# A change to a kernel

A Trainium2 kernel in raw Bass. Each change is traced through the code before it is run; then its result is given, and at the end why.

## The inputs

From the reference program:

~~~python
D_MODEL = 1024
BATCH = 1
SEQ = 1024
DEPTH = 1
CHUNK = 64
Q_BLOCK = 128
HEAD_DIM = 64
N_HEADS_FOX = 8
N_HEADS_DSA = 8
IDX_HEADS = 8
IDX_DIM = 64
TOPK_MAX = 256
ROPE_THETA = 10000.0
N_GROUPS = 4
EXPERTS_PER_GROUP = 8
N_EXPERTS = N_GROUPS * EXPERTS_PER_GROUP
TOP_K_INNER = 2
D_EXPERT = 512
EPS = 1e-6
W_FOX = N_HEADS_FOX * HEAD_DIM
W_DSA = N_HEADS_DSA * HEAD_DIM
IN_SPLITS = (W_FOX, W_FOX, W_FOX, N_HEADS_FOX,
             W_DSA, HEAD_DIM, HEAD_DIM,
             IDX_HEADS * IDX_DIM, IDX_DIM, IDX_HEADS,
             D_MODEL, D_MODEL)
IN_COLS = 3 * W_FOX + N_HEADS_FOX + W_DSA + 2 * HEAD_DIM + IDX_HEADS * IDX_DIM + IDX_DIM + IDX_HEADS + 2 * D_MODEL
POOL_WINDOWS = (2, 4, 8, 16)
POOL_GROUPS = len(POOL_WINDOWS)
POOL_WIDTH = D_MODEL // 2
POOL_GROUP_DIM = POOL_WIDTH // POOL_GROUPS
RNN_WIDTH = D_MODEL
RNN_HEADS = 16
RNN_HEAD_DIM = RNN_WIDTH // RNN_HEADS
RNN_CONV = 4
LRU_C = 8.0
D_FF = 3 * D_MODEL
FFN_CONV = 3
PLE_DIM = 256
N_BRANCH = 2
def setup_inputs(seed=0):
    out = dict(first_inputs(seed))
    for name, value in second_inputs(seed + 1).items():
        if name != "x":
            out[name + "_2"] = value
    return out
def setup_inputs(seed=0):
    import zlib
    import numpy as np
    out = dict(_drawn_inputs(seed))
    spreads = {}
    factors = {'norm1_g': 4.293,
     'b_gate': 8.0,
     'qn_fox': 8.0,
     'kn_fox': 8.0,
     'qn_dsa': 8.0,
     'kn_dsa': 8.0,
     'router_b_grp': 33.189,
     'router_b_exp': 30.842,
     'b_rg_gates_2': 21.748,
     'ffn_conv_b_2': 5.176,
     'g_ple_gate_2': 8.0,
     'g_ple_post_2': 3.818,
     'norm2_g': 3.838,
     'g_mix_pre_2': 2.877,
     'g_mix_post_2': 3.319,
     'pool_scale_2': 3.786,
     'g_ffn_post_2': 3.512}
    for name, (base, spread) in spreads.items():
        noise = np.random.default_rng([zlib.crc32(name.encode()), seed]).standard_normal(out[name].shape)
        drawn = base * np.exp(spread * noise) if base else spread * noise
        out[name] = __import__('jax').numpy.asarray(drawn.astype(out[name].dtype))
    for name, factor in factors.items():
        out[name] = (out[name] * factor).astype(out[name].dtype)
    return out
~~~

## The kernel

This version passes the check below. Parts that the changes do not touch are left out, as marked.

~~~python
from contextlib import ExitStack
import numpy as np
import concourse.bass as bass
from concourse import mybir
F32 = mybir.dt.float32
F32R = mybir.dt.float32r
BF16 = mybir.dt.bfloat16
I32 = mybir.dt.int32
ACT = mybir.ActivationFunctionType
ALU = mybir.AluOpType
AX = mybir.AxisListType
ds = bass.ds
P = 128
D = 1024
T = 1024
KD = D // P
NB = T // P
HALF = 512
HD = 64
NH = 8
TOPK = 256
EPS = 1e-6
SCALE = HD ** -0.5
# ... lines 24 to 54 left out
VECTORS = [
    [("ada_b", 48), ("norm1_g", 8), ("norm2_g", 8), ("b_gate", 16), ("g_mix_pre_2", 8),
# ... lines 57 to 62 left out
VROWS = [sum(n for _, n in t) for t in VECTORS]
# ... lines 64 to 71 left out
ITEMS = [("iq", 4), ("keys", 1), ("dviwfl", 1), ("gates", 16), ("fv", 4), ("qkd", 12), ("proj", 16), ("wout", 8),
         ("pool", 4), ("rx", 8), ("g2", 16), ("rg", 8), ("mix", 16), ("wo", 8),
         ("ffn0", 24), ("ffn1", 24), ("ffn2", 24), ("plep", 2), ("pleg", 8)]
N0 = {}
_at = 0
for _name, _n in ITEMS:
    N0[_name] = _at
    _at += _n
# ... lines 80 to 85 stand in the diff
    return ap.rearrange(f"{' '.join(names)} -> ({' '.join(names)})")
def program(nc, A, out):
    alloc = nc.alloc_sbuf_tensor_at
    sems, suffix = {}, ""
    def S(name):
        if name not in sems:
            sems[name] = nc.alloc_semaphore(name=name + suffix)
        return sems[name]
# ... lines 94 to 102 left out
    o_b = place(98304)
    o_bh, o_bl, o_c = o_b, o_b + 32768, o_b + 65536
# ... lines 105 to 108 left out
    Ah = alloc("Ah", [P, KD, T], F32R, offset=o_ah)
    Al = alloc("Al", [P, KD, T], F32R, offset=o_al)
# ... lines 111 to 113 left out
    TT = alloc("TT", [P, 4, T], F32, offset=o_t)
    def small(name, shape, dt=F32):
        n = int(np.prod(shape[1:])) * (2 if dt == BF16 else 4)
        return alloc(name, shape, dt, offset=place((n + 31) // 32 * 32))
    ident = small("ident", [P, P])
# ... lines 119 to 125 left out
    MOD = small("MOD", [P, 48])
# ... lines 127 to 129 left out
    eps = small("eps", [P, 1])
    bs = small("bs", [P, 10, 8])
    att = small("att", [P, 4, 4])
    gq = small("gq", [P, 13])
    one = small("one", [P, 1])
    small_end = at
    def vec(name, j=0, n=1):
        return VEC[:, VCOL[name] + j:VCOL[name] + j + n]
# ... lines 138 to 150 left out
    trig = alloc("trig", [P, 4, T], F32, offset=o_b + 71936)
    QKD = alloc("QKD", [P, 12, T], F32, offset=o_b)
    IQ = alloc("IQ", [P, 4, T], F32, offset=o_b + 32768)
    KX = alloc("KX", [P, T], F32, offset=o_b + 49152)
    V = alloc("V", [P, NB, 512], F32, offset=o_b + 53248)
    DV = alloc("DV", [P, NB, HD], F32, offset=o_b + 69632)
    SCW = [(b + 1) * P for b in range(NB)]
    SCO = [sum(SCW[:b]) for b in range(NB)]
    SC = alloc("SC", [P, sum(SCW)], F32, offset=o_b + 71680)
    SQ = alloc("SQ", [P, 2, T], F32, offset=o_b + 90112)
    E = alloc("E", [P, 8, T], F32, offset=o_b)
    nF = alloc("nF", [NH, T], F32, offset=o_b + 8192)
    FZ = alloc("FZ", [P, 6, NB, NH], F32, offset=o_b + 16384)
    incl = alloc("incl", [P, P], F32, offset=o_b + 16384 + 2048)
    junk = alloc("junk", [P, T], BF16, offset=o_b + 28672)
    junk_act = alloc("junk_act", [P, T], BF16, offset=o_b + 30720)
# ... lines 167 to 172 stand in the diff
    o_rw = o_t + 12288
    rw = alloc("rw", [P, KD, 36], F32, offset=o_rw)
# ... lines 175 to 178 left out
    SHROW = alloc("SHROW", [P, D], F32, offset=o_b + 45056)
    R = lambda name, shape, off, dt=F32: alloc(name, shape, dt, offset=o_b + 49152 + off)
# ... lines 181 to 251 left out
    acc = [nc.alloc_psum_tensor(f"acc{i}", [P, T], F32) for i in range(2)]
    XX = nc.alloc_psum_tensor("XX", [P, T], F32)
    X = [XX[:, i * HALF:(i + 1) * HALF] for i in range(2)]
    Y = nc.alloc_psum_tensor("Y", [P, T], F32)
# ... lines 256 to 273 left out
    WOUT = A["w_out"][0].rearrange("(k p) n -> p k n", p=P)
# ... lines 275 to 307 left out
    def load(sp, n, r, src, k=KD, m=P, first=False, part=0):
        if not first:
            sp.wait_ge(w_lo, n - 1)
        sp.dma_start(wraw[:, r, 0:k, part:part + m], src).then_inc(w_land[r], 16)
    def load_run(sp, n0, n, src_of, k=KD):
# ... lines 313 to 315 left out
    def split(pool, n, r, land, k=KD, m=P, first=False, hi=whi, lo=wlo):
        ch = chain(pool, "pool")
# ... lines 318 to 322 left out
        pool.tensor_tensor(lo[:, r, 0:k, 0:m], wraw[:, r, 0:k, 0:m], hi[:, r, 0:k, 0:m].bitcast(F32),
                           ALU.subtract).then_inc(w_lo, 1)
    def split_run(pool, n0, n, k=KD):
        ch = chain(pool, "pool")
# ... lines 327 to 352 left out
    def ada_rows(dve, ch, total, rows, k, to=None, first=0):
# ... lines 354 to 358 left out
    def ada_columns(pe, total, cols, n):
# ... lines 360 to 362 left out
        last.then_inc(S("ada_cols"), 1)
    @block.gpsimd
    def _(pool):
        ch = chain(pool, "pool")
# ... lines 367 to 374 left out
        ch(pool.affine_select(out=causb[:], in_=causb[:], compare_op=ALU.is_ge, fill=NEG, base=0,
                              pattern=[[-1, P]], channel_multiplier=1))
        ch(pool.affine_select(out=strict[:], in_=strict[:], compare_op=ALU.is_gt, fill=0.0, base=0,
                              pattern=[[1, P]], channel_multiplier=-1))
        pool.sem_inc(S("setup"), 1)
    @block.sync
    def _(sp):
# ... lines 382 to 389 left out
        for t, tile in enumerate(VECTORS):
            for name, n in tile:
# ... lines 392 to 397 left out
                else:
                    src = flat(A[name])
                    sp.dma_start(vlate[r0:r0 + n, t, :], src.rearrange("(j p) -> j p", p=P)).then_inc(S("vec_in"), 16)
# ... lines 401 to 405 left out
    def _(pe):
        pe.wait_ge(S("setup"), 1)
        pe.wait_ge(S("c_in"), 48)
        pe.transpose(Y[:, HALF:HALF + EARLY_VEC], early[0:EARLY_VEC, :], ident[0:EARLY_VEC, 0:EARLY_VEC])
        pe.transpose(Y[:, 0:KD], crow[0:KD, :], ident[0:KD, 0:KD]).then_inc(S("setup"), 1)
        for b in range(NB):
            pe.wait_ge(S(f"block_in{b}"), 16)
        for m in range(KD):
# ... lines 414 to 416 left out
            for b in range(NB):
                last = pe.transpose(acc[m % 2][:, b * P:(b + 1) * P], xrows[:, b, m * P:(m + 1) * P], ident[:])
# ... lines 419 to 421 left out
        for b in range(NB):
            last = pe.matmul(Y[:, b * P:(b + 1) * P], rootb[:, b, :], ident[:], start=True, stop=True)
        last.then_inc(S("n1_spread"), 1)
        for r in range(2):
            pe.wait_ge(acc_free[r], KD // 2)
        pe.wait_ge(S("ada_sum"), 1)
# ... lines 428 to 445 stand in the diff
        act.dma_start(crow[0:KD, :], flat(A["c"]).rearrange("(j p) -> j p", p=P)).then_inc(S("c_in"), 16)
        for name, n in VECTORS[0][:2]:
# ... lines 448 to 450 left out
        ch(act.activation(cact[:, 0, :], Y[:, 0:KD], ACT.Sigmoid))
        act.sem_inc(S("setup"), 1)
        act.preload_act_table_set("natural_log_exp_and_others")
        for b in range(NB):
            act.wait_ge(S(f"block_in{b}"), 16)
            ch(act.activation(xsq[:], xrows[:, b, :], ACT.Square, accum_out=bs[:, 0, b:b + 1]))
        ch(act.activation(bs[:, 1, :], bs[:, 0, :], ACT.Ln, scale=1.0 / D, bias=eps[:]))
        ch(act.activation(bs[:, 1, :], bs[:, 1, :], ACT.Exp, scale=-0.5))
        act.sem_inc(S("n1_root"), 1)
        for m in range(KD):
            act.wait_ge(S("xT_ps"), m + 1)
            ch(act.activation(C[:, m, :], acc[m % 2][:], ACT.Copy))
# ... lines 463 to 465 left out
    def _(dve):
        ch = chain(dve, "dve")
        dve.wait_ge(S("setup"), 3)
        ch(dve.tensor_tensor(cact[:, 1, :], cact[:, 0, :], Y[:, 0:KD], ALU.mult))
        ch(dve.tensor_copy(VEC[:, 0:EARLY_VEC], Y[:, HALF:HALF + EARLY_VEC]))
        ch(dve.tensor_scalar(bs[:, 4, :], vec("ada_b", 8, 8), 1.0, None, ALU.add))
        dve.sem_inc(S("setup"), 1)
        def rows(q, k):
            dve.wait_ge(S(f"ada_land{k}" if q else f"m_land{k}"), 16)
            end = k == SUMMED[q][-1]
            ada_rows(dve, ch, XX[:], adaraw[q][:, k, :], k, TT[:, 2 + q, :] if end else None, SUMMED[q][0])
# ... lines 477 to 492 left out
        dve.wait_ge(S("ada_cols"), 1)
# ... lines 494 to 498 left out
    def mean_square(tag, src, tmp, wait, summed=0):
# ... lines 500 to 531 left out
        ch = chain(act, "act")
        act.wait_ge(S(mean_done[0]), mean_done[1])
        ch(act.activation(r, Y[:], ACT.Ln, bias=eps[:]))
        ch(act.activation(r, r, ACT.Exp, scale=-0.5))
        act.sem_inc(S(tag + "_root"), 1)
    def newton_step(dve, ch, tag, r, t, to=None):
# ... lines 538 to 556 left out
    def mean_half(pe, h, squares, first, last, done):
        pe.matmul(Y[:, tokens(h)], meanD[:], squares[:, tokens(h)], start=first, stop=last).then_inc(done, 1)
    def root_half(act, tag, r, h, mean, done="_mean"):
        ch = chain(act, "act")
# ... lines 561 to 570 left out
    def high_half(act, tag, m, h, gain):
        act.activation(Ah[:, m, tokens(h)], C[:, m, tokens(h)], ACT.Copy, scale=gain(m)).then_inc(S(tag + "_hi"), 1)
    def low_half(dve, tag, m, h, gain):
        dve.wait_ge(S(tag + "_hi"), KD * h + m + 1)
        dve.scalar_tensor_tensor(Al[:, m, tokens(h)], C[:, m, tokens(h)], gain(m), Ah[:, m, tokens(h)].bitcast(F32),
                                 ALU.mult, ALU.subtract).then_inc(S(tag + "_lo"), 1)
    def split_rows(tag, m, act=None, dve=None, gain=None):
        if act is not None:
            act.activation(Ah[:, m, :], C[:, m, :], ACT.Copy, scale=gain(m)).then_inc(S(tag + "_hi"), 1)
# ... lines 580 to 583 left out
    def normed(tag, src, rstd, gain, shift, dh, dl, wait, keep=False):
        @block.vector
        def _(dve):
            ch = chain(dve, "dve")
            def scale(m):
                ch(dve.scalar_tensor_tensor(src[:, m, :], src[:, m, :], gain(m), rstd, ALU.mult, ALU.mult))
                dve.sem_inc(S(tag + "_scaled"), 1)
            def low(m):
                dve.wait_ge(S(tag + "_hi"), m + 1)
                if shift is None or keep:
                    low_part = dve.tensor_tensor(dl[:, m, :], src[:, m, :], dh[:, m, :].bitcast(F32), ALU.subtract)
                else:
                    low_part = dve.scalar_tensor_tensor(dl[:, m, :], src[:, m, :], shift(m), dh[:, m, :].bitcast(F32),
                                                        ALU.add, ALU.subtract)
                low_part.then_inc(S(tag + "_lo"), 1)
            wait(dve)
            scale(0)
            scale(1)
            for m in range(KD):
                if m + 2 < KD:
                    scale(m + 2)
                low(m)
        @block.scalar
        def _(act):
            for m in range(KD):
                act.wait_ge(S(tag + "_scaled"), m + 1)
                if keep:
                    chain(act, "act")(act.activation(src[:, m, :], src[:, m, :], ACT.Identity, bias=shift(m)))
                if shift is None or keep:
                    high_part = act.activation(dh[:, m, :], src[:, m, :], ACT.Copy)
                else:
                    high_part = act.activation(dh[:, m, :], src[:, m, :], ACT.Identity, bias=shift(m))
                high_part.then_inc(S(tag + "_hi"), 1)
    @block.vector
    def _(dve):
        ch = chain(dve, "dve")
        def scale(m):
            dve.scalar_tensor_tensor(scaled[:, m, :], C[:, m, :], gm[:, 0, m:m + 1], Y[:], ALU.mult, ALU.mult)\
# ... lines 622 to 635 stand in the diff
            dve.scalar_tensor_tensor(Al[:, m, :], scaled[:, m, :], MOD[:, m:m + 1], Ah[:, m, :].bitcast(F32),
                                     ALU.add, ALU.subtract).then_inc(S("n1_lo"), 1)
    @block.scalar
# ... lines 639 to 645 stand in the diff
        ch(dve.tensor_tensor(tmp, x, TT[:, 0, :], ALU.mult))
        ch(dve.tensor_tensor(swapped, swapped, TT[:, 1, :], ALU.mult))
        ch(dve.tensor_tensor(x, tmp, swapped, ALU.add))
    def swap_halves(act, dst, src, done):
        for q in range(4):
            act.dma_start(dst[32 * q:32 * q + 32, :], src[32 * (q ^ 1):32 * (q ^ 1) + 32, :]).then_inc(done, 16)
# ... lines 652 to 655 left out
    row = lambda t, j: t[:, ds(j, 1), :].rearrange("p a n -> p (a n)")
    half = lambda h: slice(HD * (h % 2), HD * (h % 2) + HD)
# ... lines 658 to 663 stand in the diff
    for _g, (_j, _b, _c, _w) in enumerate(dot_pairs):
        for _e in range(2):
# ... lines 666 to 672 left out
    def _(sp):
        for n in (2, 3):
            load(sp, n, n % 2, W1[:, :, C_IQ + n * P:C_IQ + (n + 1) * P])
        load(sp, 4, 0, W1[:, :, C_IK:C_IK + HD], m=HD)
        load(sp, 4, 0, W1[:, :, C_DK:C_DK + HD], m=HD, part=HD, first=True)
        load(sp, 5, 1, W1[:, :, C_DV:C_DV + HD], m=HD)
        load(sp, 5, 1, W1[:, :, C_IW:C_IW + 8], m=8, part=HD, first=True)
        load(sp, 5, 1, W1[:, :, C_FL:C_FL + 8], m=8, part=HD + 8, first=True)
# ... lines 681 to 683 left out
        for j in range(16):
            load(sp, G0 + j, j % 2, W1[:, :, C_G + j * P:C_G + (j + 1) * P])
            if j == 3:
                sp.wait_ge(S("k_norm"), 4)
                swap_halves(sp, E[:, 7, :], KX[:], S("k_swapped"))
            if j >= 4:
                gate_out(j - 4)
        for j in range(4):
            load(sp, V0 + j, j % 2, W1[:, :, C_FV + j * P:C_FV + (j + 1) * P])
# ... lines 693 to 709 left out
    def _(pe):
# ... lines 711 to 714 left out
        def mean_of(src, bank, done):
            for h in range(2):
                last = pe.matmul(bank[:, h * HALF:(h + 1) * HALF], meanH[:], src[:, h * HALF:(h + 1) * HALF],
                                 start=True, stop=True)
            last.then_inc(S(done), 1)
# ... lines 720 to 731 left out
        def between(n, k):
# ... lines 733 to 742 left out
            if n == G0 + 5 and k == 3:
                pe.wait_ge(S("lf_done"), 1)
                pe.wait_ge(S("dots_free0"), len(dot_pairs))
                for b in range(NB):
                    o = Y[0:NH, b * P:(b + 1) * P]
# ... lines 748 to 751 left out
            if V0 < n <= V0 + 4 and k == 2:
# ... lines 753 to 758 left out
                rows_of(E[:, 4 + j % 2, :], P, "v_turned")
            if Q0 < n and k == 3:
                q_mean(n - Q0 - 1)
        def q_mean(j):
            pe.wait_ge(S("q_sq"), j + 1)
            if j == 0:
                pe.wait_ge(S("v_rows"), 5)
# ... lines 766 to 773 stand in the diff
        for j in range(KD):
            pe.wait_ge(S("n1_lo"), j + 1)
            for r in range(2):
                for h in range(2):
                    o, cols = acc[r][:, tokens(h)], tokens(h)
                    pe.matmul(o, whi0[:, r, j, :], Ah[:, j, cols], start=(j == 0), stop=False)
                    pe.matmul(o, whi0[:, r, j, :], Al[:, j, cols], start=False, stop=False)
                    last = pe.matmul(o, wlo0[:, r, j, :], Ah[:, j, cols], start=False, stop=(j == KD - 1))
                if j == KD - 1:
                    last.then_inc(w_used, 1)
            if j == 3:
                pe.wait_ge(S("vec_in"), 16 * N_VEC)
                for t, n in enumerate(VROWS):
                    skip = 0 if t else EARLY_VEC
                    last = pe.transpose(XX[:, t * P + skip:t * P + n], vlate[0:n - skip, t, :], ident[0:n - skip, 0:n - skip])
                last.then_inc(S("setup"), 1)
        for n in range(2, Q0 + 12):
            product(pe, n, n % 2, Ah, Al, free=take(n % 2),
                    m=HD + 16 if n == 5 else P, after=lambda k, n=n: between(n, k))
            if n == 5:
                pe.wait_ge(S("k_norm"), 1)
                mean_of(SQ[:, 0, :], XX, "k_norm")
        q_mean(11)
    @block.scalar
    def _(act):
        ch = chain(act, "act")
        def out_of(n, *parts):
            act.wait_ge(w_used, n + 1)
            for dst, src, func, kw in parts:
                ch(act.activation(dst, src, func, **kw))
# ... lines 804 to 844 left out
        def relus(first, last):
            for g in range(first, last):
                j, b, c, w = dot_pairs[g]
                act.wait_ge(S("dots"), g + 1)
                for e in range(2):
# ... lines 850 to 852 left out
                    ch(act.activation(E[:, u % 4, c:c + w], two_banks[g % 2][:, e * HALF:e * HALF + w], ACT.Relu))
                    act.sem_inc(S(f"dots_free{g % 2}"), 1)
                    act.sem_inc(S("relu"), 1)
        def gate(j):
            act.wait_ge(w_used, G0 + j + 1)
            if j >= 2:
                act.wait_ge(S(f"gates1_st{j % 2}"), 16 * (j // 2))
            ch(act.activation(TT[:, 2 + j % 2, :], acc[j % 2][:], ACT.Sigmoid, bias=vec("b_gate", j)))
            act.sem_inc(acc_free[j % 2], 1)
            act.sem_inc(S("gate_done"), 1)
        def count_above(i):
            act.wait_ge(S("mid"), i + 1)
            for b in BY_ACT:
                ch(act.activation(junk_act[:, 0:SCW[b]], SCb[b], ACT.Sign, bias=bs[:, 2, b - 2:b - 1],
                                  scale=-1.0, accum_out=bs[:, 3, b - 2:b - 1]))
            act.sem_inc(S("signs"), 1)
        def v_rows(j):
            act.wait_ge(S("v_turned"), j + 2)
            ch(act.activation(V[:, :, j * P:(j + 1) * P], rows, ACT.Copy))
            act.sem_inc(S("v_rows"), 1)
        for j in range(3):
# ... lines 874 to 886 stand in the diff
                    count_above(26 + 2 * j + i)
                if j and i == 0:
                    v_rows(j - 1)
            out_of(V0 + j, copy(E[:, 4 + j % 2, :], acc[j % 2][:]))
# ... lines 891 to 895 left out
        def q_out(j):
            if j >= 2:
                act.wait_ge(S("q_normed"), j - 1)
            if Q_TILES[j] == 6:
                act.wait_ge(S("searched"), 2)
            if Q_TILES[j] == 0:
                act.wait_ge(S("nF_st"), 16)
            out_of(Q0 + j, copy(QKD[:, Q_TILES[j], :], acc[j % 2][:]), (SQ[:, j % 2, :], acc[j % 2][:], ACT.Square, {}))
            act.sem_inc(S("q_sq"), 1)
# ... lines 905 to 911 stand in the diff
            act.wait_ge(S("q_normed"), j + 1)
            if j:
                act.wait_ge(S("q_roped"), j)
            swap_halves(act, E[:, 6, :], QKD[:, 8 + j, :], S("q_swapped"))
        for j in range(12):
            q_out(j)
            if j == 1:
                q_root(j)
            if 1 <= j <= 4:
                q_swap(j - 1)
            if j != 1:
                q_root(j)
    @block.vector
    def _(dve):
        ch = chain(dve, "dve")
# ... lines 927 to 929 left out
        for t, n in enumerate(VROWS):
            skip = 0 if t else EARLY_VEC
            ch(dve.tensor_copy(VEC[:, t * P + skip:t * P + n], XX[:, t * P + skip:t * P + n]))
        a, n, u = trig[:, 0, :], trig[:, 1, :], trig[:, 2, :]
        ch(dve.tensor_copy(u, posi[:]))
        ch(dve.tensor_scalar(a, u, vec("freq"), None, ALU.mult))
        ch(dve.tensor_scalar(n, a, 1.0 / TWO_PI, ROUND, ALU.mult, ALU.add))
        ch(dve.tensor_scalar(n, n, ROUND, None, ALU.subtract))
# ... lines 938 to 946 left out
        for j in range(13):
            src = "qn_fox" if j < 4 else "kn_fox" if j < 8 else "qn_dsa" if j < 12 else "kn_dsa"
# ... lines 949 to 953 left out
        z, e, l, t, fz, before = (FZ[:, k, :, :] for k in (0, 1, 2, 3, 4, 5))
# ... lines 955 to 1023 left out
        def ranked(b, above, tied, rank):
            w, c = SCW[b], slice(b - 2, b - 1)
            above, tied, rank = above[:, 0:w], tied[:, 0:w], rank[:, 0:w]
            ch(dve.tensor_scalar(above, SCb[b], high[:, c], None, ALU.is_gt, ALU.add, accum_out=cnt[:, c]))
            ch(dve.tensor_scalar(need[:, c], cnt[:, c], -1.0, float(TOPK), ALU.mult, ALU.add))
            ch(dve.scalar_tensor_tensor(tied, SCb[b], low[:, c], above, ALU.is_ge, ALU.subtract))
            ch(dve.tensor_tensor_scan(rank, tied, above, 0.0, ALU.add, ALU.bypass))
        def masked(b, above, tied, rank):
            w, c = SCW[b], slice(b - 2, b - 1)
            above, tied, rank = above[:, 0:w], tied[:, 0:w], rank[:, 0:w]
            ch(dve.scalar_tensor_tensor(tied, rank, need[:, c], tied, ALU.is_le, ALU.mult))
            ch(dve.tensor_tensor(above, above, tied, ALU.add))
            ch(dve.tensor_scalar(SCb[b], above, 1.0, -NEG, ALU.subtract, ALU.mult))
        def q_norm(j):
            tile = Q_TILES[j]
            dve.wait_ge(S("q_root"), j + 1)
            normalise(QKD[:, tile, :], gq[:, tile:tile + 1], TT[:, 2 + j % 2, :], SQ[:, j % 2, :], two_banks[j % 2][:])
            dve.sem_inc(S("q_normed"), 1)
        def q_rope(j):
            dve.wait_ge(S("q_swapped"), 64 * j + 64)
            rotate(dve, ch, QKD[:, 8 + j, :], E[:, 6, :], E[:, 7, :])
            dve.sem_inc(S("q_roped"), 1)
# ... lines 1046 to 1069 stand in the diff
        sp.wait_ge(w_used, N0["qkd"] + 12)
        def forget_sums(j):
            if j >= 2:
                sp.wait_ge(S("s_max"), 2 * NB * (j - 1))
# ... lines 1074 to 1079 stand in the diff
            if n in (2, 10):
                forget_sums(2 + n // KD)
            if n >= 2:
                sp.wait_ge(S("ada_used"), len(SUMMED[0]) + len(SUMMED[1]) + n - 1)
            ada_load(sp, TT[:, n % 2, :], 2 + n // KD, n % KD, S("ada2_land%d" % (n % 2)))
    @block.tensor
# ... lines 1086 to 1091 stand in the diff
            for c in range(0, SCW[b], HALF):
                w = min(HALF, SCW[b] - c)
# ... lines 1094 to 1103 left out
        def turn(u):
            for s in (2 * u, 2 * u + 1):
                pe.wait_ge(S("p_ready"), s + 1)
                for i, (c, n) in enumerate(groups[s]):
                    g = g0[s] + i
# ... lines 1109 to 1120 stand in the diff
            if b == 0 and 0 <= q < 4:
                pe.wait_ge(S("o_out"), 2 * pair)
                ada_columns(pe, TT[:, 2 + q % 2, :], Y[:, HALF:HALF + KD], q + 3)
            if b == 4 and 0 <= q < 4:
                pe.wait_ge(S("mod_out"), q + 1)
            pe.wait_ge(S("pt_ready"), g0[2 * u + 2])
            for k in range(b + 1):
                for e in range(2):
                    h = 2 * j + e
                    v = V[:, k, h * HD:(h + 1) * HD] if kind == "fox" else DV[:, k, :]
# ... lines 1131 to 1137 stand in the diff
            if u + 2 < len(units):
                scores(u + 2)
# ... lines 1140 to 1144 left out
    def _(dve):
        ch = chain(dve, "dve")
        def biased(s):
            kind, j, b = units[s // 2]
# ... lines 1149 to 1159 stand in the diff
        def scaled(s):
# ... lines 1161 to 1167 stand in the diff
                dve.wait_ge(S("ada2_land%d" % (n % 2)), 16 * (n // 2 + 1))
                ada_rows(dve, ch, TT[:, 2 + q % 2, :], TT[:, n % 2, :], k)
                if k == KD - 1:
# ... lines 1171 to 1182 stand in the diff
            if u + 1 < len(units):
                biased(2 * u + 2)
# ... lines 1185 to 1200 stand in the diff
                g = g0[s] + i
                act.wait_ge(S("p_turned"), g + 1)
                act.activation(PT[s % 4][:, c:c + n, :], X[g % 2][:, 0:n * P].rearrange("p (a b) -> p a b", b=P),
                               ACT.Copy).then_inc(S("pt_ready"), 1)
        def out_of_bank(u):
            kind, j, b = units[u]
            act.wait_ge(S("pv"), u + 1)
# ... lines 1208 to 1214 stand in the diff
            if u + 1 < len(units):
                exps(2 * u + 2)
                exps(2 * u + 3)
            turned(2 * u)
# ... lines 1219 to 1237 stand in the diff
            n = 2 * m + N0["proj"]
            load(sp, n, 0, WPF[:, :, ds(m * P, P)], k=4)
            load(sp, n + 1, 1, WPD[:, :, ds(m * P, P)], k=4)
        def gate_pair(m, r):
            for g in range(2):
# ... lines 1243 to 1249 stand in the diff
            for r in range(2):
# ... lines 1251 to 1256 stand in the diff
            if m:
# ... lines 1258 to 1264 stand in the diff
                sp.dma_start(rw[:, :, N_GRP:], A["router_w_exp"][0].rearrange("(k p) n -> p k n", p=P)).then_inc(S("rt_in"), 16)
                sp.dma_start(rbias[:, 0:N_GRP], A["router_b_grp"].broadcast_to([P, N_GRP])).then_inc(S("rt_in"), 16)
# ... lines 1267 to 1269 left out
        for m in range(KD - 3, KD):
            x1_out(m)
            if m == KD - 2:
                sp.wait_ge(w_used, N0["wout"] + 8)
# ... lines 1274 to 1277 left out
    def _(pool):
        split_run(pool, N0["proj"], 16, k=4)
        split_run(pool, N0["wout"], 8)
    LOGITS = N_GRP + N_EXP
    shift2 = lambda j: MOD[:, 24 + j:25 + j]
    gain2 = lambda m: gm[:, 1, m:m + 1]
    def route(pe, j):
        pe.wait_ge(S("n2_lo"), j + 1)
        for h in range(2):
            o, cols = Y[0:LOGITS, h * HALF:(h + 1) * HALF], slice(h * HALF, (h + 1) * HALF)
            pe.matmul(o, rwh[:, j, :], Ah[:, j, cols], start=(j == 0), stop=False)
            pe.matmul(o, rwh[:, j, :], Al[:, j, cols], start=False, stop=False)
            last = pe.matmul(o, rwl[:, j, :], Ah[:, j, cols], start=False, stop=(j == KD - 1))
# ... lines 1291 to 1319 left out
    def _(dve):
        ch = chain(dve, "dve")
# ... lines 1322 to 1345 left out
        for m in range(KD):
            dve.wait_ge(w_used, N0["wout"] + m + 1)
# ... lines 1348 to 1362 left out
    def _(act):
        ch = chain(act, "act")
        with act.Fori(0, 4) as i:
            for r in range(2):
                m = 2 * i + r
                act.wait_ge(S("merge_sum"), m + 1)
                act.activation(row(Bh, m), TT[:, 2 * r, :], ACT.Copy).then_inc(S("merge_hi"), 1)
        def gained(m):
            act.wait_ge(S("n2_lo"), m + 1)
            act.wait_ge(S("x1T_st"), 16 * (m + 1))
            act.activation(C[:, m, :], C[:, m, :], ACT.Copy, scale=gain2(m)).then_inc(S("n2_gained"), 1)
        act.preload_act_table_set(LN_EXP)
        for m in range(KD):
            if m:
                gained(m - 1)
            if m == KD - 1:
                act.wait_ge(S("shift_row_ps"), 1)
                act.wait_ge(w_used, N0["wout"] + 8)
                act.activation(SHROW[:], XX[:], ACT.Copy).then_inc(S("shift_row"), 1)
# ... lines 1382 to 1436 left out
        ch = chain(act, "act")
# ... lines 1438 to 1442 left out
        ch(act.activation(root2, root2, ACT.Exp, scale=-0.5))
# ... lines 1444 to 1465 left out
        ch = chain(pool, "pool")
# ... lines 1467 to 1473 left out
        ch = chain(dve, "dve")
# ... lines 1475 to 1524 left out
        upto, taken_by, after, before = (rNt[:, k, :] for k in range(4))
# ... lines 1526 to 1588 left out
    def _(sp):
# ... lines 1590 to 1616 left out
        end = last_slot(sp)
# ... lines 1618 to 1624 left out
        sp.wait_ge(S("up_lo"), end * UPS + UPS)
# ... lines 1626 to 1629 left out
    def _(pool):
# ... lines 1631 to 1655 left out
        end = last_slot(pool)
# ... lines 1657 to 1711 left out
    def _(act):
# ... lines 1713 to 1717 left out
        def rows_hi(s):
            act.wait_ge(S("x_turned"), s + 1)
            turned_rows(lambda k, src: act.activation(XTh[:, k, :], src, ACT.Copy).then_inc(S("x_hi"), 1))
        def high_up(s, q, first=False):
# ... lines 1722 to 1724 left out
            act.activation(mhi[:, q, :], mraw[:, q, :], ACT.Copy).then_inc(S("up_hi"), 1)
        def high_down(s, j):
            act.wait_ge(S(f"m_land{UPS + j}"), s * 16 + 16)
            act.wait_ge(S("down_used"), s * 4 + j + 1)
            act.activation(mhi[:, UPS + j, :], mraw[:, UPS + j, :], ACT.Copy).then_inc(S("down_hi"), 1)
        def result(s):
            act.wait_ge(S("down_used"), s * 4 + 8)
            act.wait_ge(S("ys_free"), s + 1)
            act.activation(YO[:], acc[1][:], ACT.Copy).then_inc(S("y_out"), 1)
        def slot(s, first=False, last=False):
# ... lines 1735 to 1745 left out
            act.activation(HTh[:], Y[:, 0:HALF].rearrange("p (m n) -> p m n", m=4), ACT.Copy).then_inc(S("h_hi"), 1)
# ... lines 1747 to 1750 left out
        end = last_slot(act)
# ... lines 1752 to 1754 left out
        slot(end, last=True)
        for j in range(2):
            act.wait_ge(w_land[j], landed[N0["pool"] + j])
            act.activation(whi[:, j, :, :], wraw[:, j, :, :], ACT.Copy).then_inc(S("pool_hi"), 1)
        result(end)
        act.wait_ge(w_land[0], landed[N0["pool"] + 2])
        act.activation(whi2[:, 0, :, :], wraw[:, 0, :, :], ACT.Copy).then_inc(S("pool_hi"), 1)
# ... lines 1762 to 1764 left out
    def _(dve):
# ... lines 1766 to 1790 left out
        def slot(s, first=False, last=False):
# ... lines 1792 to 1805 left out
            dve.tensor_tensor(HTl[:], Y[:, 0:HALF].rearrange("p (m n) -> p m n", m=4), HTh[:].bitcast(F32),
                              ALU.subtract).then_inc(S("h_lo"), 1)
        end = last_slot(dve)
# ... lines 1809 to 1811 left out
        slot(end, last=True)
        def low_pool(j, hi, lo):
            dve.wait_ge(S("pool_hi"), j + 1)
            dve.tensor_tensor(lo, wraw[:, j % 2, :, :], hi.bitcast(F32), ALU.subtract).then_inc(w_lo, 1)
# ... lines 1816 to 1822 left out
        ch = chain(dve, "dve")
# ... lines 1824 to 1835 left out
    def scale_rows(act, b):
        act.wait_ge(S(f"block_in{b}"), 32)
        act.activation(G12[:, 0, b, :], G12[:, 0, b, :], ACT.Copy, scale=WTOK[:, 0, b:b + 1]).then_inc(S("y_scaled"), 1)
# ... lines 1839 to 1873 left out
        ch = chain(pool, "pool")
# ... lines 1875 to 1921 left out
        ch = chain(act, "act")
# ... lines 1923 to 1942 left out
        ch = chain(dve, "dve")
# ... lines 1944 to 2003 left out
    def _(act):
        ch = chain(act, "act")
# ... lines 2006 to 2038 left out
            act.sem_inc(S("mult"), 1)
# ... lines 2040 to 2047 left out
        for j in range(KD):
            if j < 4:
                act.wait_ge(S("pooled"), j + 1)
                act.activation(Bl2[:, j, :], UP[:, j, :], ACT.Copy).then_inc(S("d_hi"), 1)
# ... lines 2052 to 2055 left out
            act.activation(Bh[:, j, :], C[:, j, :], ACT.Copy).then_inc(S("lru_hi"), 1)
    @block.vector
    def _(dve):
        ch = chain(dve, "dve")
# ... lines 2060 to 2067 left out
        def pooled_unit(i):
# ... lines 2069 to 2071 left out
            step = i - (0, 3, 7, 12)[g]
# ... lines 2073 to 2203 left out
        ch = chain(pool, "pool")
# ... lines 2205 to 2245 left out
        product_half(pe, 0, 1, Ah, Al, w_used, after=mean4)
# ... lines 2247 to 2250 left out
        ch = chain(dve, "dve")
# ... lines 2252 to 2267 left out
    def _(act):
        ch = chain(act, "act")
        with act.Fori(0, 4) as i:
            for r in range(2):
                m = 2 * i + r
                act.wait_ge(S("merge_sum"), m + 1)
                act.activation(row(Ah, m), TT[:, 2 * r, :], ACT.Copy).then_inc(S("merge_hi"), 1)
# ... lines 2275 to 2278 left out
        ch = chain(act, "act")
# ... lines 2280 to 2331 left out
        ch = chain(dve, "dve")
# ... lines 2333 to 2384 left out
    for c in range(CH):
        n0 = N0[f"ffn{c}"]
        @block.sync
        def _(sp):
# ... lines 2389 to 2393 left out
            else:
# ... lines 2395 to 2401 left out
                for t in range(2):
                    sp.wait_ge(w_lo, N0["plep"] + t - 1)
                    sp.dma_start(wraw[:, t, :, :].rearrange("p (k m) n -> p k (m n)", k=2),
                                 WPP[:, :, t * HALF:(t + 1) * HALF]).then_inc(w_land[t], 16)
# ... lines 2406 to 2414 left out
        def _(pe):
# ... lines 2416 to 2420 left out
            if c == CH - 1:
                pe.wait_ge(S("p_in"), 16)
                for k in range(2):
                    for b in range(NB):
                        last = pe.transpose(p_banks[k][:, b * P:(b + 1) * P], PR[:, b, k * P:(k + 1) * P], ident[:])
                    last.then_inc(S("p_turned"), 1)
# ... lines 2427 to 2489 left out
        def _(act):
            ch = chain(act, "act")
            with act.Fori(0, 4) as i:
                ch.enter(i, 2)
                for r in range(2):
# ... lines 2495 to 2499 left out
                    act.activation(row(Bh, j), TT[:, 2 * r, :], ACT.Copy).then_inc(S("hid_hi"), 1)
# ... lines 2501 to 2555 left out
    def _(act):
        ch = chain(act, "act")
        for k in range(2):
            act.wait_ge(S("p_turned"), k + 1)
            act.activation(pTh[:, k, :], p_banks[k][:], ACT.Copy).then_inc(S("p_hi"), 1)
# ... lines 2561 to 2606 left out
        ch = chain(dve, "dve")
# ... lines 2608 to 2702 left out
~~~

## The check

Each version is built for the chip and then run in the instruction-level simulator with its race detector on. The run must end, and the outputs must be finite and agree with the reference within bounds. A version can fail by a data race, a semaphore race, a deadlock, NaN or inf, wrong values, a read of memory that it has not written, or a refusal by the build. The simulator fills memory that was never written with NaN and refuses most reads of bytes that still belong to an earlier tile.

## Change 1, to the kernel above

~~~diff
--- before.py
+++ after.py
@@ -80,6 +80,7 @@
 N_VEC = sum(2 if n == 1 else 1 for t in VECTORS for _, n in t) - 1
 EARLY_VEC = 56
 DIRECT = ((), (7,))
+SHIFT_END = (0, 2, 7)
 SUMMED = [[k for k in range(8) if k not in d] for d in DIRECT]
 def flat(ap):
     names = [f"a{i}" for i in range(len(ap.shape))]
@@ -167,6 +168,7 @@
     IK = alloc("IK", [P, T], F32, offset=o_b + 24576)
     nFb = [alloc(f"nFb{h}", [P, T], F32, offset=o_ah + 4096 * h) for h in range(4)]
     Pb = [alloc(f"Pb{i}", [P, T], F32, offset=(o_ah + 16384 if i < 2 else o_al - 8192) + 4096 * i) for i in range(6)]
+    PbV = [alloc(f"PbV{i}", [P, T], F32, offset=o_b + 53248 + 4096 * i) for i in range(4)]
     PT = [alloc(f"PT{i}", [P, NB, P], F32, offset=(o_ah + 24576 if i < 2 else o_b + 81920) + 4096 * i) for i in range(4)]
     OF = alloc("OF", [P, 4, T], F32, offset=o_al + 16384)
     OD = alloc("OD", [P, 4, T], F32, offset=o_b)
@@ -428,18 +430,20 @@
         for m in range(KD):
             last = pe.matmul(acc[0][:, 8 + m:9 + m], TT[:, 2, m * P:(m + 1) * P], one[:], start=True, stop=True)
         last.then_inc(S("ada_cols"), 1)
-        shift = [acc[1][:, 0:1]] + [acc[0][:, HALF + m:HALF + m + 1] for m in range(1, KD)]
-        pe.matmul(acc[0][:, HALF:HALF + KD], ident[:], bs[:, 9, :], start=True, stop=False)
+        shift = [acc[1][:, 0:1]] + [XX[:, HALF * (m > 2) + m:HALF * (m > 2) + m + 1] for m in range(1, KD)]
         pe.wait_ge(S("ada_sum"), 2)
+        for k in DIRECT[1]:
+            pe.wait_ge(S(f"ada_land{k}"), 16)
         for m in range(KD):
             pe.matmul(shift[m], TT[:, 3, m * P:(m + 1) * P], one[:], start=(m == 0), stop=False)
-        for k in DIRECT[1]:
-            pe.wait_ge(S(f"ada_land{k}"), 16)
-            for m in range(KD):
+            for k in DIRECT[1]:
                 last = pe.matmul(shift[m], adaraw[1][:, k, m * P:(m + 1) * P], cact[:, 1, k:k + 1],
-                                 start=False, stop=(m in (0, KD - 1)))
-                if m in (0, KD - 1):
-                    last.then_inc(S("ada_cols"), 1)
+                                 start=False, stop=(m in SHIFT_END))
+            if m in SHIFT_END:
+                last.then_inc(S("ada_cols"), 1)
+            if m == 0:
+                for h in range(2):
+                    pe.matmul(XX[:, h * HALF:h * HALF + KD], ident[:], bs[:, 9, :], start=True, stop=False)
     @block.scalar
     def _(act):
         ch = chain(act, "act")
@@ -622,14 +626,18 @@
                .then_inc(S("n1_scaled"), 1)
         dve.wait_ge(S("n1_spread"), 1)
         dve.wait_ge(S("xT_done"), KD)
+        def shifts(i):
+            m0, m1 = (0, 1, 3, 8)[i:i + 2]
+            src = XX[:, HALF * (i > 1) + m0:HALF * (i > 1) + m1] if i else acc[1][:, 0:1]
+            dve.wait_ge(S("ada_cols"), 2 + i)
+            dve.tensor_tensor(MOD[:, m0:m1], src, vec("ada_b", m0, m1 - m0), ALU.add).then_inc(S("n1_shift"), 1)
         scale(0)
-        dve.wait_ge(S("ada_cols"), 2)
-        dve.tensor_tensor(MOD[:, 0:1], acc[1][:, 0:1], vec("ada_b", 0, 1), ALU.add).then_inc(S("n1_shift"), 1)
+        shifts(0)
         scale(1)
-        dve.wait_ge(S("ada_cols"), 3)
-        dve.tensor_tensor(MOD[:, 1:8], acc[0][:, HALF + 1:HALF + 8], vec("ada_b", 1, 7), ALU.add)\
-           .then_inc(S("n1_shift"), 1)
+        shifts(1)
         for m in range(KD):
+            if m == 1:
+                shifts(2)
             if m + 2 < KD:
                 scale(m + 2)
             dve.wait_ge(S("n1_hi"), m + 1)
@@ -639,7 +647,7 @@
     def _(act):
         act.wait_ge(S("n1_spread"), 1)
         for m in range(KD):
-            act.wait_ge(S("n1_shift"), 2 if m else 1)
+            act.wait_ge(S("n1_shift"), 1 + sum(m > end for end in SHIFT_END[:2]))
             act.wait_ge(S("n1_scaled"), m + 1)
             act.activation(Ah[:, m, :], scaled[:, m, :], ACT.Identity, bias=MOD[:, m:m + 1]).then_inc(S("n1_hi"), 1)
     def rotate(dve, ch, x, swapped, tmp):
@@ -658,6 +666,7 @@
     G0, V0, Q0 = N0["gates"], N0["fv"], N0["qkd"]
     Q_TILES = (8, 9, 10, 11, 0, 4, 1, 5, 2, 6, 3, 7)
     two_banks = (Y, XX)
+    q_bank = lambda j: Y if j == 11 else two_banks[j % 2]
     index_units = [(j, b, e) for j in range(4) for b in range(2, NB) for e in range(2)]
     dot_pairs = [(j, b, c, min(HALF, SCW[b] - c)) for j in range(4) for b in range(2, NB) for c in range(0, SCW[b], HALF)]
     relus_of = {}
@@ -766,8 +775,8 @@
             if j == 1:
                 pe.wait_ge(S("searched"), 1)
             if j >= 2:
-                pe.wait_ge(S("q_normed"), j - 1)
-            mean_of(SQ[:, j % 2, :], two_banks[j % 2], "q_mean")
+                pe.wait_ge(S("q_normed"), 11 if j == 11 else j - 1)
+            mean_of(SQ[:, j % 2, :], q_bank(j), "q_mean")
         for r in range(2):
             pe.wait_ge(w_lo, r + 1)
             pe.wait_ge(acc_free[r], take(r))
@@ -874,13 +883,13 @@
             relus(*dots_after(j))
             gate(j)
         for j in range(3, 16):
+            gate(j)
             count_above(2 * j - 6)
             if j == 6:
                 act.wait_ge(S("nF_sum"), 1)
                 ch(act.activation(nF[:], Y[0:NH, :], ACT.Copy, scale=-1.0 / SCALE))
                 act.sem_inc(S("nF_done"), 1)
             count_above(2 * j - 5)
-            gate(j)
         for j in range(4):
             for i in range(2):
                 if 26 + 2 * j + i < SEARCH:
@@ -905,7 +914,7 @@
         def q_root(j):
             act.wait_ge(S("q_mean"), j + 1)
             r = TT[:, 2 + j % 2, :]
-            ch(act.activation(r, two_banks[j % 2][:], ACT.Ln, bias=eps[:]))
+            ch(act.activation(r, q_bank(j)[:], ACT.Ln, bias=eps[:]))
             ch(act.activation(r, r, ACT.Exp, scale=-0.5))
             act.sem_inc(S("q_root"), 1)
         def q_swap(j):
@@ -1046,24 +1055,29 @@
         for b in range(2):
             ch(dve.memset(SCb[b], 0.0))
             ch(dve.memset(SC[0:HD, SCO[b] + b * P + HD:SCO[b] + (b + 1) * P], NEG))
-        for b in range(2, NB - 1):
+        for b in range(2, NB - 2):
             ranked(b, E[:, 0, :], E[:, 1, :], E[:, 3, :])
             masked(b, E[:, 0, :], E[:, 1, :], E[:, 3, :])
-        late = (NB - 1, E[:, 7, :], E[:, 6, :], E[:, 3, :])
-        for j in range(12):
+        late = (E[:, 7, :], E[:, 6, :], E[:, 3, :])
+        for j in range(11):
             q_norm(j)
             if 1 <= j <= 4:
                 q_rope(j - 1)
+            if j == 4:
+                ranked(NB - 2, *late)
+                masked(NB - 2, *late)
             if j == 5:
-                ranked(*late)
+                ranked(NB - 1, *late)
             if j == 6:
-                masked(*late)
+                masked(NB - 1, *late)
                 dve.sem_inc(S("searched"), 1)
     units = [(kind, j, b) for kind in ("fox", "dsa") for j in range(4) for b in range(NB)]
     groups = [[(c, min(4, b + 1 - c)) for c in range(0, b + 1, 4)] for _, _, b in units for _ in range(2)]
     g0 = [sum(len(g) for g in groups[:s]) for s in range(2 * len(units) + 1)]
     nmax, psum = (lambda s: att[:, 0, s % 4:s % 4 + 1]), (lambda s: att[:, 1, s % 4:s % 4 + 1])
     rinv = lambda s: att[:, 2, s % 4:s % 4 + 1]
+    MOVED, SPLIT_OF = 10 * NB, 5 * NB + 4
+    weights_at = lambda s: PbV[s % 6 - 2] if s >= MOVED and s % 6 >= 2 else Pb[s % 6]
     @block.sync
     def _(sp):
         sp.wait_ge(S("nF_st"), 16)
@@ -1074,6 +1088,7 @@
             for h in (2 * j, 2 * j + 1):
                 sp.dma_start(nFb[h % 4][:], nFd[h:h + 1, :].broadcast_to([P, T])).then_inc(S("nF_in"), 16)
         forget_sums(0)
+        sp.wait_ge(S("s_max"), 1)
         forget_sums(1)
         sp.wait_ge(S("q_roped"), 4)
         for n in range(4 * KD):
@@ -1086,6 +1101,8 @@
     def _(pe):
         def scores(u):
             kind, j, b = units[u]
+            if u == 3 * NB:
+                pe.wait_ge(S("q_normed"), 14)
             for e in range(2):
                 pe.wait_ge(acc_free[e], take(e))
             q, k = (QKD[:, j, :], QKD[:, 4 + j, :]) if kind == "fox" else (QKD[:, 8 + j, :], KX[:])
@@ -1109,12 +1126,14 @@
                     if g >= 2:
                         pe.wait_ge(S("pt_ready"), g - 1)
                     for m in range(c, c + n):
-                        last = pe.transpose(X[g % 2][:, (m - c) * P:(m - c + 1) * P], Pb[s % 6][:, m * P:(m + 1) * P],
+                        last = pe.transpose(X[g % 2][:, (m - c) * P:(m - c + 1) * P], weights_at(s)[:, m * P:(m + 1) * P],
                                             ident[:])
                     last.then_inc(S("p_turned"), 1)
         def values(u):
             kind, j, b = units[u]
             pair = u // NB
+            if u == 0:
+                pe.wait_ge(S("q_normed"), 12)
             if pair and b % 4 == 0:
                 pe.wait_ge(S("o_out"), 2 * (pair - 1) + b // 4 + 1)
             q = pair - 2
@@ -1131,7 +1150,7 @@
                     last = pe.matmul(Y[half(e), b * P:(b + 1) * P], v, PT[(2 * u + e) % 4][:, k, :],
                                      start=(k == 0), stop=(k == b))
             last.then_inc(S("pv"), 1)
-        pe.wait_ge(S("q_normed"), 12)
+        pe.wait_ge(S("q_normed"), 11)
         scores(0)
         scores(1)
         for u in range(len(units)):
@@ -1149,11 +1168,15 @@
             w = SCW[b]
             dve.wait_ge(S("s_ps"), s + 1)
             if kind == "fox" and b == 0:
-                dve.wait_ge(S("nF_in"), 16 * max(2 * j + 2, 4))
+                dve.wait_ge(S("nF_in"), 16 * (2 * j + 2))
+            if s == NB:
+                dve.wait_ge(S("nF_in"), 64)
             if s >= 6:
                 dve.wait_ge(S("p_turned"), g0[s - 5])
+            if s == MOVED:
+                dve.wait_ge(S("pv"), 4 * NB)
             bias = nFb[(2 * j + s % 2) % 4][:, 0:w] if kind == "fox" else SCb[b]
-            ch(dve.tensor_tensor_reduce(Pb[s % 6][:, 0:w], acc[s % 2][:, 0:w], bias, -SCALE, 3e38, ALU.add, ALU.min,
+            ch(dve.tensor_tensor_reduce(weights_at(s)[:, 0:w], acc[s % 2][:, 0:w], bias, -SCALE, 3e38, ALU.add, ALU.min,
                                         nmax(s)))
             dve.sem_inc(acc_free[s % 2], 1)
             dve.sem_inc(S("s_max"), 1)
@@ -1161,7 +1184,7 @@
             dve.wait_ge(S("exps"), s + 1)
             ch(dve.reciprocal(rinv(s), psum(s)))
             w = SCW[units[s // 2][2]]
-            dve.tensor_scalar(Pb[s % 6][:, 0:w], Pb[s % 6][:, 0:w], rinv(s), None, ALU.mult).then_inc(S("p_ready"), 1)
+            dve.tensor_scalar(weights_at(s)[:, 0:w], weights_at(s)[:, 0:w], rinv(s), None, ALU.mult).then_inc(S("p_ready"), 1)
         def ada(n):
             q, k = n // KD, n % KD
             if 0 <= q < 4:
@@ -1171,12 +1194,23 @@
                     dve.sem_inc(S("ada_sum"), 1)
             q -= 1
             if k == 3 and 0 <= q < 4:
-                dve.wait_ge(S("ada_cols"), q + 4)
+                dve.wait_ge(S("ada_cols"), q + 5)
                 c = 16 + KD * q
                 ch(dve.tensor_tensor(MOD[:, c:c + KD], Y[:, HALF:HALF + KD], vec("ada_b", c, KD), ALU.add))
                 dve.sem_inc(S("mod_out"), 1)
                 if q == 3:
                     ch(dve.scalar_tensor_tensor(gm[:, 1, :], MOD[:, 32:40], 1.0, vec("norm2_g", 0, 8), ALU.add, ALU.mult))
+        def last_key(step):
+            x, r, t = QKD[:, Q_TILES[11], :], TT[:, 3, :], SQ[:, 1, :]
+            if step == 0:
+                dve.wait_ge(S("q_root"), 12)
+                ch(dve.scalar_tensor_tensor(t, r, -0.5, r, ALU.mult, ALU.mult))
+                ch(dve.scalar_tensor_tensor(t, Y[:], EPS, t, ALU.add, ALU.mult))
+            if step == 1:
+                ch(dve.scalar_tensor_tensor(r, t, 1.5, r, ALU.add, ALU.mult))
+            if step == 2:
+                ch(dve.scalar_tensor_tensor(x, x, gq[:, Q_TILES[11]:Q_TILES[11] + 1], r, ALU.mult, ALU.mult))
+            dve.sem_inc(S("q_normed"), 1)
         biased(0)
         biased(1)
         for u in range(len(units)):
@@ -1185,16 +1219,27 @@
                 biased(2 * u + 3)
             scaled(2 * u)
             scaled(2 * u + 1)
+            if u < 3:
+                last_key(u)
             ada(u - NB)
+            if SPLIT_OF + 1 <= u < SPLIT_OF + 5:
+                j = u - SPLIT_OF - 1
+                dve.wait_ge(S("o_hi"), j + 1)
+                if j == 0:
+                    dve.wait_ge(S("p_turned"), g0[MOVED])
+                dve.tensor_tensor(Al[:, j, :], OF[:, j, :], Ah[:, j, :].bitcast(F32), ALU.subtract)\
+                   .then_inc(S("o_lo"), 1)
     @block.scalar
     def _(act):
         ch = chain(act, "act")
         def exps(s):
             w = SCW[units[s // 2][2]]
             act.wait_ge(S("s_max"), s + 1)
-            act.activation(Pb[s % 6][:, 0:w], Pb[s % 6][:, 0:w], ACT.Exp, bias=nmax(s), scale=-1.0,
+            act.activation(weights_at(s)[:, 0:w], weights_at(s)[:, 0:w], ACT.Exp, bias=nmax(s), scale=-1.0,
                            accum_out=psum(s)).then_inc(S("exps"), 1)
         def turned(s):
+            if s == 3:
+                act.wait_ge(S("q_normed"), 13)
             if s >= 4:
                 act.wait_ge(S("pv"), s // 2 - 1)
             for i, (c, n) in enumerate(groups[s]):
@@ -1208,7 +1253,7 @@
             cols = slice((b - 3) * P, (b + 1) * P)
             dst = OF if kind == "fox" else OD
             act.activation(dst[:, j, cols], Y[:, cols], ACT.Copy).then_inc(S("o_out"), 1)
-        act.wait_ge(S("q_normed"), 12)
+        act.wait_ge(S("q_normed"), 11)
         exps(0)
         exps(1)
         for u in range(len(units)):
@@ -1219,19 +1264,22 @@
             turned(2 * u + 1)
             if u and units[u - 1][2] % 4 == 3:
                 out_of_bank(u - 1)
+            if SPLIT_OF <= u < SPLIT_OF + 4:
+                if u == SPLIT_OF:
+                    act.wait_ge(S("o_out"), 8)
+                act.activation(Ah[:, u - SPLIT_OF, :], OF[:, u - SPLIT_OF, :], ACT.Copy).then_inc(S("o_hi"), 1)
         out_of_bank(len(units) - 1)
         act.wait_ge(S("o_out"), 16)
-        for j in range(8):
-            src = OF if j < 4 else OD
-            act.activation(Ah[:, j, :], src[:, j % 4, :], ACT.Copy).then_inc(S("o_hi"), 1)
+        for j in range(4):
+            act.activation(Ah[:, 4 + j, :], OD[:, j, :], ACT.Copy).then_inc(S("o_hi"), 1)
     @block.vector
     def _(dve):
         ch = chain(dve, "dve")
-        for j in range(8):
-            dve.wait_ge(S("o_hi"), 8 if j == 4 else j + 1)
-            src = OF if j < 4 else OD
-            ch(dve.tensor_tensor(Al[:, j, :], src[:, j % 4, :], Ah[:, j, :].bitcast(F32), ALU.subtract))
-            dve.sem_inc(S("o_lo"), 1)
+        dve.wait_ge(S("o_hi"), 8)
+        dve.wait_ge(S("o_lo"), 4)
+        for j in range(4):
+            dve.tensor_tensor(Al[:, 4 + j, :], OD[:, j, :], Ah[:, 4 + j, :].bitcast(F32), ALU.subtract)\
+               .then_inc(S("o_lo"), 1)
     @block.sync
     def _(sp):
         def weights(m):
@@ -1243,7 +1291,7 @@
                 sp.dma_start(TT[:, 2 * r + g, :], gates1[ds(m * P + g * D, P), :]).then_inc(S(f"gate_in{r}"), 16)
         for m in range(2):
             weights(m)
-        sp.wait_ge(S("o_lo"), 8)
+        sp.wait_ge(S("mod_out"), 4)
         for m in range(2):
             gate_pair(m, m)
         with sp.Fori(1, 4) as i:
@@ -1251,6 +1299,8 @@
                 weights(2 * i + r)
                 sp.wait_ge(S("merged"), 2 * i + r - 1)
                 gate_pair(2 * i + r, r)
+        for m in range(2):
+            load(sp, N0["wout"] + m, m, WOUT[:, :, m * P:(m + 1) * P])
         sp.dma_start(C[:], tiles(x0T)).then_inc(S("x0T_in"), 16)
         def x1_out(m):
             sp.wait_ge(S("x1_done"), m + 1)
@@ -1258,7 +1308,8 @@
                 sp.wait_ge(S("x1T_st"), 16 * m)
             sp.dma_start(x1T[m * P:(m + 1) * P, :], C[:, m, :]).then_inc(S("x1T_st"), 16)
         for m in range(KD):
-            load(sp, N0["wout"] + m, m % 2, WOUT[:, :, m * P:(m + 1) * P])
+            if m >= 2:
+                load(sp, N0["wout"] + m, m % 2, WOUT[:, :, m * P:(m + 1) * P])
             if m == 2:
                 sp.wait_ge(S("merged"), 8)
                 sp.dma_start(rw[:, :, 0:N_GRP], A["router_w_grp"][0].rearrange("(k p) n -> p k n", p=P)).then_inc(S("rt_in"), 16)
~~~

### Trace

1. Hunks, in order.
- `SHIFT_END = (0, 2, 7)`; `PbV`, four tiles at o_b+53248.
- PE startup: the shift columns move from acc[0] bank 1 to both XX banks; `ada_cols` steps change.
- DVE `shifts(i)`; the ACT wait on `n1_shift` goes by group.
- `q_bank`: tile 11's mean goes to Y instead of XX; the `q_mean` wait and `q_root` follow.
- `gate(j)` moves ahead of the counts.
- `late` covers NB-2 and NB-1; `q_norm` runs 11 times.
- `weights_at`, MOVED = 80, SPLIT_OF = 44; new waits on `s_max`, `nF_in`, `q_normed`, `pv`.
- `last_key`; OF is split during attention.
- Sync: `o_lo` 8 becomes `mod_out` 4; two wout loads move up.

2. Shift columns. shift[0] is acc[1][:,0]; m=1,2 are XX columns 1,2; m=3..7 are XX columns 515..519. Is XX still DVE's running total? `pe.wait_ge(S("ada_sum"), 2)` precedes, and the second sum ends in TT[:,3]. After m=0 the two `ident` by `bs[:, 9, :]` matmuls, each with start=True, clear one bank apiece and set bits on its 8 columns. Everything after accumulates with start=False. acc[1]'s start at m=0 touches another bank, so no partial sum is lost. This is the per-bank clear that the Trainium skill's PSUM page describes.

3. Bank conflicts. `ada_cols` reaches 2 at m=0, 3 at m=2 and 4 at m=7. DVE's `shifts(1)` reads XX bank 0 after 3, while PE is writing bank 1 only. `shifts(2)` waits for 4. PE's vector transposes at j==3 rewrite XX after `n1_lo` 4. That needs `n1_hi` 4, for which ACT at m=3 waited `n1_shift` 1+2=3, hence `shifts(2)` has finished. `low` reads MOD[:,m] only after `n1_hi` m+1, which is behind the MOD write.

4. Does that order stall? DVE runs scale 0, shift 0, scale 1, shift 1, then m=0 with scale(2) and a wait for `n1_hi` 1 (needs `n1_shift` 1), then `shifts(2)`. PE needs nothing from DVE between these steps. Later counts: 4 at the start plus q+1 gives q+5, as edited. No stall.

5. Gate order. Could `gate(j)` first starve the search? gate(3) needs `w_used` G0+4; gate(5) needs G0+6, and there PE waits `lf_done` and `dots_free0`. The relus behind `dots_free0` come before j=3. The DVE lines that raise `lf_done` are left out; so are those that raise `k_norm` 4, which holds sync at j==3. If either sat after a search step that waits for a later `signs`, ACT would be stuck. FZ is named just before the left-out stretch, but that settles nothing. The printed sync gate loop and PE `between` show no wait on `signs` or `nF_done`. No cycle appears in printed lines; this remains an unseen risk.

6. Late masks. These bytes are QKD[7], QKD[6], QKD[3]. Tile 6 comes at j=9 behind `searched` 2, tile 3 at j=10, tile 7 at j=11, on the same ACT queue after that wait. The masks use separate cnt/need columns.

7. Tile 11. `q_mean(11)` waits `q_normed` 11, so DVE has read Y for j=10, and ACT's read came before that. Scores start at `q_normed` 11: XX's last reader is q_norm(9), so transposes into X are free. `values(0)` writes Y only after 12, i.e. after step 0 has read Y. The temporary SQ[:,1] is o_b+94208, exactly PT[3]; `turned(3)` waits for 13, and step 1 is t's last read. PT[2] is SQ[:,0], finished at 11. QKD[7] is K of fox j=3, first read by scores(24), which waits for 14. TT[:,3] is next written by `ada` at u≥8 on DVE.

8. Can those waits cycle? Step 0 follows scaled(0), scaled(1), which need only exps 0,1; biased(2), (3) need scores(1), issued before the loop. Step 1 needs biased(4), (5) from scores(2), which PE issues before values(0). ACT has run exps(4), (5) before turned(2), (3) at u=1, and DVE's scaled(2), (3) need only exps from u=0. Progress holds.

9. `nF_in`. Heads 0,1 give 32. Can head 2's partial increments meet the wait for 32? Sync issues heads 2,3 only after `s_max` 1, and biased(0) passed its wait before that. s=8 waits 64; heads 4,5 are issued at `s_max` 16, later. At s=32 the wait is 96. Sync reaches forget_sums(3) at n=10 after `ada_used` counted ada(7), which DVE runs at u=15 after biased(32). Each wait is settled before further increments.

10. PbV. Its bytes 53248..69632 are V's 16384 bytes. DV begins at 69632, KX ends at 53248. First use is s=80, slot 80%6=2, PbV[0]; DVE first waits `pv` 32, all fox values. Slots 0,1 stay in Pb. For s=86, `p_turned` g0[81] covers s=80. The DVE, ACT and PE uses all go through `weights_at`.

11. OF split. ACT at u=44..47 writes Ah[0..3], the nFb bytes; their last reader is s=63, long ordered by `s_max`. `o_out` 8 covers OF. DVE at u=45..48 writes Al[0..3], formerly Pb[2..5], after `p_turned` g0[80], which covers the transposes of every s<80. `o_hi` 1 comes at the end of ACT's u=44; that needs only biased(90), (91) and scaled(88), (89), done by DVE at u=44. Al[4..7] are OF's bytes: the closing DVE block waits `o_hi` 8 and `o_lo` 4, so both readers are done. Ah[4..7] covers Pb[0,1] and PT[0,1]; ACT's last `out_of_bank` waits `pv` 64.

12. Sync. `mod_out` 4 comes at u=8+35=43, after PE's column sums from TT[:,3] and DVE's last read of TT[:,1]; nothing printed in attention touches TT afterwards. The wout loads wait `w_lo` n-1, so the wraw slot has been split; the pool order is unchanged. x0T into C still follows `merged` 6. PE's projection waits are left out; `o_lo` still reaches 8 in index order.

13. Weighing. The riskiest new accesses are the PbV overlay of V, closed by `dve.wait_ge(S("pv"), 4 * NB)`, and t over PT[3], closed by `act.wait_ge(S("q_normed"), 13)`. The left-out `lf_done` and `k_norm` producers leave some chance of deadlock. No printed line supports a fault, so the forecast is that the version should pass.

Verdict before the run: it passes the check (chance of passing: 83 in 100).

### Result

The version passed the check. It also gave the right result on a Trainium2 chip.

## Why change 1 passed

A near version failed with a data race:

~~~text
PsumBankConflict: PSUM bank conflict (core 0): DVE READ(acc0) and the earlier PE WRITE(acc0) both use PSUM bank 1, partitions 0-31, and nothing orders them: the earlier instruction is PE instruction #106 and engine DVE is only synchronized with PE instructions through #100.
Prior Instruction I-965 :  PE Matmult out=[dt.float32@acc0_set+512:[[1024, 128], [1, 512]]] in=[dt.float32r@Ah_52_set+512:[[8192, 128], [1, 512]], dt.float32r@wlo0_85_set:[[2048, 128], [1, 128]]] start_tensor_calc=False stop_tensor_calc=False tile_size=(128, 128) tile_position=(0, 0) 
[cut]
~~~

From that version to this one:

~~~diff
--- before.py
+++ after.py
@@ -431,7 +431,5 @@
             last = pe.matmul(acc[0][:, 8 + m:9 + m], TT[:, 2, m * P:(m + 1) * P], one[:], start=True, stop=True)
         last.then_inc(S("ada_cols"), 1)
-        shift = [acc[m < 3][:, HALF * (m > 0) + m:HALF * (m > 0) + m + 1] for m in range(KD)]
-        for r in range(2):
-            pe.matmul(acc[r][:, HALF:HALF + KD], ident[:], bs[:, 9, :], start=True, stop=False)
+        shift = [acc[1][:, 0:1]] + [XX[:, HALF * (m > 2) + m:HALF * (m > 2) + m + 1] for m in range(1, KD)]
         pe.wait_ge(S("ada_sum"), 2)
         for k in DIRECT[1]:
@@ -444,4 +442,7 @@
             if m in SHIFT_END:
                 last.then_inc(S("ada_cols"), 1)
+            if m == 0:
+                for h in range(2):
+                    pe.matmul(XX[:, h * HALF:h * HALF + KD], ident[:], bs[:, 9, :], start=True, stop=False)
     @block.scalar
     def _(act):
@@ -628,5 +629,5 @@
         def shifts(i):
             m0, m1 = (0, 1, 3, 8)[i:i + 2]
-            src = acc[i < 2][:, HALF * (i > 0) + m0:HALF * (i > 0) + m1]
+            src = XX[:, HALF * (i > 1) + m0:HALF * (i > 1) + m1] if i else acc[1][:, 0:1]
             dve.wait_ge(S("ada_cols"), 2 + i)
             dve.tensor_tensor(MOD[:, m0:m1], src, vec("ada_b", m0, m1 - m0), ALU.add).then_inc(S("n1_shift"), 1)
~~~

The tightest place is the PSUM home of shift columns 3 to 7. DVE reads them in `shifts(2)`, which runs only at m == 1, after `n1_lo` has already reached 1. `n1_lo` 1 releases PE's j == 0 products, which write both banks of acc[0] and acc[1].

This version puts those columns in XX bank 1. PE next writes XX at j == 3 (bank 0; bank 1 only later), after `pe.wait_ge(S("n1_lo"), j + 1)` with value 4. `n1_lo` 4 needs `n1_hi` 4, and ACT at m = 3 first waits for `n1_shift` 3, raised by `shifts(2)`. Column 0 may stay in acc[1], because `n1_lo` 1 needs `n1_hi` 1 and so `n1_shift` 1.

The near version used `acc[m < 3]`, so columns 3 to 7 lay in acc[0] bank 1. The message names a DVE read of acc0 bank 1 against a PE product with `wlo0`. PE #106 is the sixth after #100: likely j = 0, r = 0, h = 1, the sixth product, with #100 the last shift matmul, which DVE's wait for `ada_cols` 4 covers.

The deciding rule is in the message and the PSUM page: two engines on one bank and quadrant need an order.

The trace in hindsight. The forecast was right. Step 3 decided it: its chain runs from `n1_lo` 4 through `n1_hi` 4 to `n1_shift` 3. The near version's diff leaves those waits alone, but there PE's next write to the bank waited only for `n1_lo` 1, which does not include `shifts(2)`. Step 13 named other accesses as riskiest.

Step 7 is loose: "next written by `ada` at u≥8". `ada` writes TT[:,2] from u = 8; TT[:,3] comes with q = 1, n = 8, at u = 16. The conclusion stands.

Step 5 rested on left-out lines for `lf_done` and `k_norm`, and part of `between` is not printed. The pass settles that doubt: no deadlock there.

To carry over. When a PSUM result moves or its read is deferred past a signal that releases PE, find the next PE write to that bank and check that its wait chain includes the deferred read.
